# A change to a kernel

A Trainium2 kernel in Tile. Each change is traced through the code before it is run; then its result is given, and at the end why.

## The inputs

From the reference program:

~~~python
D_MODEL = 1024
BATCH = 1
SEQ = 2048
DEPTH = 1
DEC_BATCH = 1
DEC_SEQ = 64
PAST_LEN = 1024
CHUNK = 64
HEAD_DIM = 64
SB_WIDTH = D_MODEL // 2
SB_HEADS = SB_WIDTH // HEAD_DIM
POOL_WIDTH = D_MODEL // 4
POOL_WINDOWS = (2, 4, 8, 16)
POOL_GROUPS = len(POOL_WINDOWS)
POOL_GROUP_DIM = POOL_WIDTH // POOL_GROUPS
POOL_STATE = max(POOL_WINDOWS) - 1
XA_WIDTH = D_MODEL // 4
XA_HEADS = 4
XA_HEAD_DIM = XA_WIDTH // XA_HEADS
N_MEM = 256
MIX_WIDTH = SB_WIDTH + POOL_WIDTH + XA_WIDTH
IN_SIZES = (SB_WIDTH, SB_WIDTH, SB_WIDTH, SB_WIDTH, POOL_WIDTH, POOL_WIDTH, XA_WIDTH, XA_WIDTH)
IN_WIDTH = sum(IN_SIZES)
IN_SPLITS = tuple(int(i) for i in np.cumsum(IN_SIZES)[:-1])
Q_BLOCK = 128
EPS = 1e-6
kernel_name = "stick_breaking_pool_memory_hybrid_step"
_drawn_inputs = setup_inputs
def setup_inputs(seed: int = 0) -> dict:
    key = jax.random.key(seed)
    ks = jax.random.split(key, 17)
    def nrm(k, shape, s=1.0):
        return s * jax.random.normal(k, shape, jnp.float32)
    return {
        "x_prompt": nrm(ks[0], (BATCH, SEQ, D_MODEL)),
        "x_sample": nrm(ks[1], (DEC_BATCH, DEC_SEQ, D_MODEL)),
        "cache_sb_k": nrm(ks[2], (DEPTH, DEC_BATCH, PAST_LEN, SB_HEADS, HEAD_DIM)),
        "cache_sb_v": nrm(ks[3], (DEPTH, DEC_BATCH, PAST_LEN, SB_HEADS, HEAD_DIM)),
        "state_pool": nrm(ks[4], (DEPTH, DEC_BATCH, POOL_STATE, POOL_WIDTH)),
        "cache_mem_k": nrm(ks[5], (DEPTH, DEC_BATCH, N_MEM, XA_HEADS, XA_HEAD_DIM)),
        "cache_mem_v": nrm(ks[6], (DEPTH, DEC_BATCH, N_MEM, XA_HEADS, XA_HEAD_DIM)),
        "mem_prompt": nrm(ks[7], (BATCH, N_MEM, D_MODEL)),
        "g_norm": 1.0 + nrm(ks[8], (DEPTH, D_MODEL), 0.01),
        "w_in": nrm(ks[9], (DEPTH, D_MODEL, IN_WIDTH), D_MODEL ** -0.5),
        "pool_w": nrm(ks[10], (DEPTH, POOL_GROUPS, POOL_GROUP_DIM, POOL_GROUP_DIM), POOL_GROUP_DIM ** -0.5),
        "pool_scale": 1.0 + nrm(ks[11], (DEPTH, POOL_WIDTH), 0.1),
        "g_mem": 1.0 + nrm(ks[12], (DEPTH, D_MODEL), 0.01),
        "w_mem_kv": nrm(ks[13], (DEPTH, D_MODEL, 2 * XA_WIDTH), D_MODEL ** -0.5),
        "w_out": nrm(ks[14], (DEPTH, MIX_WIDTH, D_MODEL), MIX_WIDTH ** -0.5),
        "g_final": 1.0 + nrm(ks[15], (D_MODEL,), 0.01),
    }
def setup_inputs(seed=0):
    import zlib
    import numpy as np
    out = dict(_drawn_inputs(seed))
    spreads = {}
    factors = {'cache_sb_k': 5.24, 'state_pool': 3.14, 'g_norm': 5.838, 'g_mem': 5.747, 'g_final': 5.696}
    for name, (base, spread) in spreads.items():
        noise = np.random.default_rng([zlib.crc32(name.encode()), seed]).standard_normal(out[name].shape)
        drawn = base * np.exp(spread * noise) if base else spread * noise
        out[name] = __import__('jax').numpy.asarray(drawn.astype(out[name].dtype))
    for name, factor in factors.items():
        out[name] = (out[name] * factor).astype(out[name].dtype)
    return out
~~~

## The kernel

This version passes the check below.

~~~python
from contextlib import ExitStack
import concourse.bass as bass
import concourse.tile as tile
from concourse import mybir
from concourse.masks import make_identity
from concourse._compat import with_exitstack
F32 = mybir.dt.float32
F32R = mybir.dt.float32r
BF16 = mybir.dt.bfloat16
I32 = mybir.dt.int32
AF = mybir.ActivationFunctionType
ALU = mybir.AluOpType
AX = mybir.AxisListType
PSUM = bass.MemoryType.PSUM
DRAM = bass.MemoryType.DRAM
P = 128
D = 1024
T = 2048
TS = 64
PAST = 1024
NMEM = 256
KT = D // P
HIST = 15
WINDOWS = (2, 4, 8, 16)
EPS = 1e-6
NB = T // 512
UNIT = 256
NK = PAST + TS
NKB = PAST // P
Q0, K0, V0, G0, U0, GP0, QX0, GX0 = 0, 4, 8, 12, 16, 18, 20, 22
LO, HI = slice(0, 64), slice(64, P)
def f(ap):
    return ap.bitcast(F32)
@with_exitstack
def tile_hybrid_step(
    ctx: ExitStack,
    tc: tile.TileContext,
    x_prompt: bass.AP,
    x_sample: bass.AP,
    cache_sb_k: bass.AP,
    cache_sb_v: bass.AP,
    state_pool: bass.AP,
    cache_mem_k: bass.AP,
    cache_mem_v: bass.AP,
    mem_prompt: bass.AP,
    g_norm: bass.AP,
    w_in: bass.AP,
    pool_w: bass.AP,
    pool_scale: bass.AP,
    g_mem: bass.AP,
    w_mem_kv: bass.AP,
    w_out: bass.AP,
    g_final: bass.AP,
    y_prompt: bass.AP,
    y_sample: bass.AP,
    sb_k_prompt: bass.AP,
    sb_v_prompt: bass.AP,
    pool_prompt: bass.AP,
    mem_k_prompt: bass.AP,
    mem_v_prompt: bass.AP,
    sb_k_sample: bass.AP,
    sb_v_sample: bass.AP,
    pool_sample: bass.AP,
):
    nc = tc.nc
    V, A, G, PE = nc.vector, nc.scalar, nc.gpsimd, nc.tensor
    dma, store = nc.sync.dma_start, nc.gpsimd.dma_start
    x_rows = x_prompt[0]
    xs_rows = x_sample[0]
    win = w_in[0]
    wout = w_out[0]
    wmem = w_mem_kv[0]
    k_new = sb_k_prompt[0, 0].rearrange("t h d -> t (h d)")
    v_new = sb_v_prompt[0, 0].rearrange("t h d -> t (h d)")
    ks_new = sb_k_sample[0, 0].rearrange("t h d -> t (h d)")
    vs_new = sb_v_sample[0, 0].rearrange("t h d -> t (h d)")
    mk_new = mem_k_prompt[0, 0].rearrange("t h d -> t (h d)")
    mv_new = mem_v_prompt[0, 0].rearrange("t h d -> t (h d)")
    const = ctx.enter_context(tc.tile_pool(name="const", bufs=1))
    dram = ctx.enter_context(tc.tile_pool(name="dram", bufs=1, space=DRAM))
    stat = ctx.enter_context(tc.tile_pool(name="stat", bufs=4))
    edge = const.tile([P, 512], F32, name="edge")
    ident = edge[:, 384:]
    make_identity(nc, ident)
    G.memset(edge[:, :384], 0.0)
    k_d = [dram.tile([P, NB, 2, 512], F32, name=f"k_d{p}") for p in range(4)]
    q_d = [dram.tile([P, NB, 2, 512], F32, name=f"q_d{p}") for p in range(4)]
    qx_d = [dram.tile([P, 2, T], F32, name=f"qx_d{p}") for p in range(2)]
    dv_d = [dram.tile([P, NB, 4, P], F32, name=f"dv_d{p}") for p in range(4)]
    vt_d = [dram.tile([P, T], F32, name=f"vt_d{p}") for p in range(4)]
    sg_d = [dram.tile([P, T], F32, name=f"sg_d{p}") for p in range(6)]
    wo_d = [dram.tile([P, 2, D], F32, name=f"wo_d{c}") for c in range(8)]
    mix_d = [dram.tile([P, 8, 512], F32, name=f"mix_d{n}") for n in range(NB)]
    mix_s = const.tile([P, 8, TS], F32, name="mix_s")
    zs = const.tile([P, 24, TS], F32, name="zs")
    eps = const.tile([P, 1], F32, name="eps")
    V.memset(eps, EPS)
    def inverse_rms(total, n):
        v = stat.tile([P, n], F32, name="nr_v")
        V.tensor_scalar(v, total, 1.0 / D, EPS, ALU.mult, ALU.add)
        half = stat.tile([P, n], I32, name="nr_half")
        V.tensor_single_scalar(half, v.bitcast(I32), 1, op=ALU.logical_shift_right)
        y = stat.tile([P, n], F32, name="nr_y")
        V.tensor_scalar(y.bitcast(I32), half, -1.0, float(0x5F3759DF), ALU.mult, ALU.add)
        t = stat.tile([P, n], F32, name="nr_t")
        for _ in range(3):
            V.scalar_tensor_tensor(t, y, -0.5, v, ALU.mult, ALU.mult)
            V.tensor_tensor(t, t, y, ALU.mult)
            V.scalar_tensor_tensor(y, t, 1.5, y, ALU.add, ALU.mult)
        return y
    def root_of(total, n):
        root = stat.tile([P, n], F32, name="nr_root")
        A.activation(root, total, AF.Sqrt, bias=eps, scale=1.0 / D)
        v = stat.tile([P, n], F32, name="nr_v")
        V.tensor_scalar(v, total, 1.0 / D, EPS, ALU.mult, ALU.add)
        y = stat.tile([P, n], F32, name="nr_y")
        V.reciprocal(y, root)
        t = stat.tile([P, n], F32, name="nr_t")
        V.scalar_tensor_tensor(t, y, -0.5, v, ALU.mult, ALU.mult)
        V.tensor_tensor(t, t, y, ALU.mult)
        V.scalar_tensor_tensor(y, t, 1.5, y, ALU.add, ALU.mult)
        return y
    def softmax(s, rows, out):
        n = s.shape[1]
        m = stat.tile([P, 2], F32, name="sm_m")
        V.tensor_reduce(m[:rows, :n], s, AX.X, ALU.max)
        V.tensor_scalar(m[:rows, :n], m[:rows, :n], -1.0, None, ALU.mult)
        z = stat.tile([P, 2], F32, name="sm_z")
        for j in range(n):
            A.activation(
                out[:, j], s[:, j], AF.Exp, bias=m[:rows, j : j + 1], accum_out=z[:rows, j : j + 1]
            )
        zi = stat.tile([P, 2], F32, name="sm_zi")
        V.reciprocal(zi[:rows, :n], z[:rows, :n])
        for j in range(n):
            V.tensor_scalar(out[:, j], out[:, j], zi[:rows, j : j + 1], None, ALU.mult)
    def join(av, out, odd):
        own, other = (HI, LO) if odd else (LO, HI)
        A.copy(out[own], av[other])
        V.tensor_tensor(out[own], av[own], out[own], ALU.add)
    TURN = 3
    class Block:
        def __init__(self, a, j):
            self.a, self.j = a, j
            p, room = a["p"], a["room"]
            self.K = room("K").rearrange("p (a t) -> p a t", a=2)
            dma(f(self.K), k_d[p][:, j])
            self.V = f(room("V")).rearrange("p (b d) -> p b d", b=4)
            dma(self.V, dv_d[p][:, j])
            self.diag = j == a["s"]
            self.later, a["c"] = a["c"], [None] * 4
        def weigh(self, i):
            a, K, room = self.a, self.K, self.a["room"]
            n = P * (i + 1) if self.diag else 512
            w = max(n, 256)
            at = slice(P * i, P * i + P)
            z = room("z")
            for part, keys in ((0, 0), (0, 1), (1, 0)):
                for h, rows in enumerate((LO, HI)):
                    PE.matmul(
                        z[:, h, :w], a["q"][rows, part, at], K[rows, keys, :w],
                        start=(part == keys == 0), stop=(part == 1),
                    )
            c = room("c").rearrange("p (h t) -> p h t", h=2)
            A.activation(c[:, :, :n], z[:, :, :n], AF.Sigmoid, scale=-1.0)
            for h in range(2):
                cc = c[:, h, :n][:, ::-1]
                if self.diag:
                    V.tensor_tensor_scan(cc, cc, edge[:, 512 - n :][:, ::-1], 0.0, ALU.mult, ALU.max)
                else:
                    V.tensor_tensor_scan(cc, cc, cc, self.later[i][:, h, 0:1], ALU.mult, ALU.bypass)
            a["c"][i] = c
        def turn(self, kb, between):
            room = self.a["room"]
            i0 = kb if self.diag else 0
            turned = []
            for h in range(2):
                pt = room("pt").rearrange("p (i q) -> p i q", i=4)
                for i in range(i0, 4):
                    PE.transpose(pt[:, i], self.cs[i][:, h, kb * P : kb * P + P], ident)
                w = room("w").rearrange("p (i q) -> p i q", i=4)
                A.copy(w[:, i0:], pt[:, i0:])
                turned.append(w)
            between()
            return kb, i0, turned
        def gather(self, kb, i0, turned):
            a, j = self.a, self.j
            room, p, s = a["room"], a["p"], a["s"]
            if self.diag and kb == 0:
                a["av"] = room("av")
            for h, rows in enumerate((LO, HI)):
                PE.matmul(
                    a["av"][rows, i0 * P :], self.V[:, kb, rows], turned[h][:, i0:],
                    start=(self.diag and kb == 0), stop=(j == 0 and kb == 3),
                )
            if j == 0 and kb == 0:
                cols = slice(512 * s, 512 * s + 512)
                a["vt"], a["sg"] = room("vt"), room("sg")
                dma(a["vt"], vt_d[p][:, cols])
                dma(a["sg"], sg_d[p][:, cols])
            if j == 0 and kb == 3:
                o = room("o")
                V.tensor_tensor(o, a["av"], a["vt"], ALU.add)
                G.tensor_tensor(o, o, a["sg"], ALU.mult)
                store(mix_d[s][:, p], o)
    class Stream:
        def __init__(self, more):
            self.halves, self.pieces, self.credit = [], [], 0.0
            self.rate, self.more = 0.0, more
        def step(self, block, g):
            t = len(self.halves)
            self.halves.append((block, g))
            self.credit += self.rate
            self.run(self.credit - 2.0)
            turned = []
            b, old = self.halves[t - TURN] if t >= TURN else (None, 0)
            if b is not None:
                turned = [b.turn(2 * old + k, lambda: self.run(1.0)) for k in range(2)]
            if block is not None:
                for i in (2 * g, 2 * g + 1):
                    block.weigh(i)
                if g == 1:
                    block.cs = block.a["c"]
            for what in turned:
                b.gather(*what)
            self.credit = min(self.credit, 6.0)
        def run(self, n):
            n = min(n, self.credit)
            while n >= 1.0 and self.piece():
                n -= 1.0
                self.credit -= 1.0
        def piece(self):
            if not self.pieces:
                self.pieces += self.more()
            if self.pieces:
                thunk = self.pieces.pop(0)
                if thunk is not None:
                    thunk()
                    return True
            return False
        def finish(self):
            for _ in range(TURN):
                self.step(None, 0)
        def attention(self, s, room, before):
            t = 0
            for p in range(4):
                q = room("q").rearrange("p (a t) -> p a t", a=2)
                dma(f(q), q_d[p][:, s])
                a = dict(s=s, p=p, q=q, c=None, room=room)
                for j in range(s, -1, -1):
                    block = Block(a, j)
                    for g in range(2):
                        before(t)
                        self.step(block, g)
                        t += 1
    class Slots:
        def __init__(self):
            self.now, self.work = 0, []
        def after(self, delay, thunk):
            self.work.append((self.now + delay, thunk))
        def tick(self):
            self.now += 1
            for entry in [w for w in self.work if w[0] <= self.now]:
                self.work.remove(entry)
                entry[1]()
        def finish(self):
            while self.work:
                self.tick()
    rings = {}
    slots, ROWS, XSLOTS = Slots(), 2, (1, 7, 13, 16, 17, 20)
    hpool = ctx.enter_context(tc.tile_pool(name="hpool", bufs=1))
    wpool = ctx.enter_context(tc.tile_pool(name="wpool", bufs=2))
    ps_acc = ctx.enter_context(tc.tile_pool(name="ps_acc", bufs=2, space=PSUM))
    ps_t = ctx.enter_context(tc.tile_pool(name="ps_t", bufs=2, space=PSUM))
    last_scope = ctx.enter_context(ExitStack())
    ps_x = last_scope.enter_context(tc.tile_pool(name="ps_x", bufs=1, space=PSUM))
    ps_last = last_scope.enter_context(tc.tile_pool(name="ps_last", bufs=1, space=PSUM))
    sizes = [512, 512, 512, 512 + TS]
    hh = [hpool.tile([P, KT, sizes[n]], F32R, tag=f"hh{n}", name=f"hh{n}") for n in range(NB)]
    hl = [hpool.tile([P, KT, sizes[n]], F32R, tag=f"hl{n}", name=f"hl{n}") for n in range(NB - 1)]
    mscope = ctx.enter_context(ExitStack())
    mpool = mscope.enter_context(tc.tile_pool(name="mpool", bufs=1))
    mks = [mpool.tile([P, NMEM], F32R, name=f"mks{h}") for h in range(4)]
    mvs = [mpool.tile([P, 2, 4, 64], F32R, name=f"mvs{p}") for p in range(2)]
    scope = mscope.enter_context(ExitStack())
    norm = scope.enter_context(tc.tile_pool(name="norm", bufs=2))
    st = st0 = scope.enter_context(tc.tile_pool(name="st0", bufs=2))
    def normed(rows, n, gains, name, then=None):
        xts = [norm.tile([P, D], F32, tag="xt", name=f"xt_{name}{i}", bufs=4) for i in range(len(rows))]
        total = stat.tile([P, 2], F32, name="total")
        if n < P:
            V.memset(total, 1.0)
        for i, (xt, src) in enumerate(zip(xts, rows)):
            dma(xt[:n], src)
            if then:
                then()
            sq = ps_last.tile([P, D], F32, tag="acc3", name=f"sq_{name}")
            A.activation(sq[:n], xt[:n], AF.Square, accum_out=total[:n, i : i + 1])
        m = len(rows)
        r = root_of(total[:, :m], m)
        for i, xt in enumerate(xts):
            V.scalar_tensor_tensor(xt[:n], xt[:n], r[:n, i : i + 1], gains[:n], ALU.mult, ALU.mult)
        return xts
    def to_columns(xt, n, hi, lo, at, half):
        pt = ps_t.tile([P, 4, P], F32, tag="pt", name="pt_x")
        for j in range(4):
            k = 4 * half + j
            PE.transpose(pt[:, j, :n], xt[:n, k * P : (k + 1) * P], ident[:n, :n])
        h, l = (t[:, 4 * half : 4 * half + 4, at : at + n] for t in (hi, lo))
        A.copy(h, pt[:, :, :n])
        V.tensor_tensor(l, pt[:, :, :n], f(h), ALU.subtract)
    order = [QX0, QX0 + 1, GX0, GX0 + 1, U0, GP0, U0 + 1, GP0 + 1]
    order += [c0 + p for c0 in (K0, V0, Q0) for p in range(4)] + [G0, G0 + 1]
    loaded = {}
    def load_ahead():
        if order:
            c = order.pop(0)
            loaded[c] = split_weights(win[:, c * P : (c + 1) * P].rearrange("(k p) m -> p k m", p=P), wpool)
    def chunk_of(c):
        while c not in loaded:
            load_ahead()
        return loaded.pop(c)
    def split_weights(src, pool):
        wr = wpool.tile([P, KT, P], F32, tag="wr", name="wr", bufs=1)
        dma(wr, src)
        return split(wr, pool)
    def split(wr, pool):
        wh = pool.tile([P, KT, P], F32R, tag="wh", name="wh")
        wl = pool.tile([P, KT, P], F32R, tag="wl", name="wl")
        V.tensor_copy(wh, wr)
        for ks, e in ((slice(0, 4), V), (slice(4, 8), G if st is st0 else V)):
            e.tensor_tensor(wl[:, ks], wr[:, ks], f(wh[:, ks]), ALU.subtract)
        return wh, wl
    def multiply(out, w, hi, lo, k):
        wh, wl = w
        PE.matmul(out, wh[:, k], hi, start=(k == 0), stop=False)
        PE.matmul(out, wh[:, k], lo, start=False, stop=False)
        PE.matmul(out, wl[:, k], hi, start=False, stop=(k == KT - 1))
    def projection(w, n, chunk):
        if n < NB - 1:
            acc = rings["acc"][0].rearrange("p (a b) -> p a b", a=2) if rings else ps_acc.tile([P, 2, 256], F32, tag="acc", name="acc")
            parts = [(acc.rearrange("p a b -> p (a b)"), slice(0, 512))]
        else:
            acc = ps_last.tile([P, 2, 512], F32, tag="acc3", name="acc3")
            parts = [(acc[:, 0, :256], slice(0, 256)), (acc[:, 1, : 256 + TS], slice(256, 512 + TS))]
        def piece(k):
            for out, cols in parts:
                multiply(out, w, hh[n][:, k, cols], hl[n][:, k, cols], k)
            if k == KT - 1 and n == NB - 1:
                A.copy(zs[:, chunk], acc[:, 1, 256 : 256 + TS])
            return acc[:, :, :256]
        return [lambda k=k: piece(k) for k in range(KT)]
    def project(w, n, chunk):
        for piece in projection(w, n, chunk):
            acc = piece()
            slots.tick()
        return acc
    def halves(t):
        return t.rearrange("p (a b) -> p a b", a=2)
    def rows_of(src, out, n_tiles):
        pt = ps_t.tile([P, 4, P], F32, tag="pt", name="pt_r")
        for j in range(n_tiles):
            PE.transpose(pt[:, j], src[:, j * P : (j + 1) * P], ident)
        rt = st.tile([P, n_tiles, P], F32, tag="rt", name="rt", bufs=1)
        A.copy(rt[:, :n_tiles], pt[:, :n_tiles])
        store(out.rearrange("(j p) c -> p j c", p=P), rt[:, :n_tiles])
        return rt
    def split_values(rt, vv, n):
        r4 = rt[:, :n].rearrange("p n (h d) -> p n h d", h=2)
        V.tensor_copy(vv[:, :n, 0::3], r4)
        G.tensor_tensor(vv[:, :n, 1:3], r4, f(vv[:, :n, 0::3]), ALU.subtract)
    scratch = hpool.tile([P, KT, sizes[3]], F32, tag="hl3", name="scratch").rearrange("p k m -> p (k m)")
    mh, ml = hh[3][:, :, :NMEM], hh[3][:, :, NMEM : 2 * NMEM]
    gm = scratch[:, 3 * D : 4 * D]
    gn = norm.tile([P, D], F32, name="gn", bufs=1)
    root_of(eps, 1)
    def mem_chunk(c):
        src = wmem[:, c * P : (c + 1) * P].rearrange("(k p) m -> p k m", p=P)
        raw = scratch[:, (c % 3) * D : (c % 3 + 1) * D].rearrange("p (k m) -> p k m", k=KT)
        dma(raw, src)
        w = split(raw, wpool)
        acc = ps_acc.tile([P, 512], F32, tag="acc", name="acc_m")
        for k in range(KT):
            multiply(acc[:, :NMEM], w, mh[:, k], ml[:, k], k)
        zf = st.tile([P, NMEM], F32, tag="zf", name="zf")
        A.copy(zf, acc[:, :NMEM])
        p = c % 2
        if c < 2:
            even, odd = mks[2 * p], mks[2 * p + 1]
            A.copy(even[LO], acc[LO, :NMEM])
            A.copy(odd[HI], acc[HI, :NMEM])
            V.tensor_tensor(even[HI], acc[LO, :NMEM], f(even[LO]), ALU.subtract)
            V.tensor_tensor(odd[LO], acc[HI, :NMEM], f(odd[HI]), ALU.subtract)
            return lambda: rows_of(zf, mk_new[:, p * P : (p + 1) * P], 2)
        return lambda: split_values(rows_of(zf, mv_new[:, p * P : (p + 1) * P], 2), mvs[p], 2)
    def norm_group(n):
        pieces = []
        for t in range(4 * n, 4 * n + 4, 2):
            xts = []
            def piece(i, half, t=t, xts=xts):
                if not xts:
                    xts += normed([x_rows[u * P : (u + 1) * P, :] for u in (t, t + 1)], P, gn, f"x{t}_")
                to_columns(xts[i], P, hh[n], hl[n], ((t + i) % 4) * P, half)
            pieces += [lambda i=i, half=half, piece=piece: piece(i, half) for i in range(2) for half in range(2)]
        return pieces
    def norm_sample():
        (xt,) = normed([xs_rows], TS, gn, "s")
        for half in range(2):
            to_columns(xt, TS, hh[3], hl[3], 512, half)
    def tokens(n):
        return slice(512 * n, 512 * n + 512)
    def gate(acc, out):
        A.activation(out, acc, AF.Sigmoid)
        V.tensor_tensor(out, acc, out, ALU.mult)
    def queries(acc, n, c):
        q = st.tile([P, 2, 512], F32R, tag="s", name="q")
        hi, lo = halves(q[:, 0]), halves(q[:, 1])
        A.activation(hi, acc, AF.Copy, scale=0.125)
        V.scalar_tensor_tensor(lo, acc, 0.125, f(hi), ALU.mult, ALU.subtract)
        store(q_d[c][:, n] if c < 4 else qx_d[c - 4][:, :, tokens(n)], f(q))
    def gates(acc, n, c):
        sg = st.tile([P, 512], F32, tag="zf", name="sg")
        gate(acc, halves(sg))
        store(sg_d[c][:, tokens(n)], sg)
    def keys(acc, n, p):
        zf = st.tile([P, 512], F32, tag="zf", name="zf")
        V.tensor_copy(halves(zf), acc)
        k = st.tile([P, 2, 512], F32R, tag="s", name="k")
        A.copy(halves(k[:, 0]), acc)
        G.tensor_tensor(k[:, 1], zf, f(k[:, 0]), ALU.subtract)
        store(k_d[p][:, n], f(k))
        slots.after(ROWS, lambda: rows_of(zf, k_new[tokens(n), p * P : (p + 1) * P], 4))
    def values(acc, n, p):
        zv = st.tile([P, 1 + 512], F32, tag="zf", name="zv")
        if n:
            V.tensor_copy(zv[:, 0:1], last_values[0][:, 512:])
        else:
            V.memset(zv[:, 0:1], 0.0)
        last_values[:] = [zv]
        A.copy(halves(zv[:, 1:]), acc)
        store(vt_d[p][:, tokens(n)], zv[:, 1:])
        two = st.tile([P, 2, 512], F32, tag="s", name="dv")
        dz, dr = two[:, 0], two[:, 1].rearrange("p (j c) -> p j c", j=4)
        G.tensor_tensor(dz, zv[:, :512], zv[:, 1:], ALU.subtract)
        def rows():
            rows_of(zv[:, 1:], v_new[tokens(n), p * P : (p + 1) * P], 4)
            pt = ps_t.tile([P, 4, P], F32, tag="pt", name="pt_d")
            for j in range(4):
                PE.transpose(pt[:, j], dz[:, j * P : (j + 1) * P], ident)
            A.copy(dr, pt)
            store(dv_d[p][:, n], dr)
        slots.after(ROWS, rows)
    last_values = []
    mxs = normed([mem_prompt[0, :P, :]], P, gm, "m0", lambda: dma(gm, g_mem[0:1, :].broadcast_to([P, D])))
    mxs += normed([mem_prompt[0, P:, :]], P, gm, "m1")
    for t in range(2):
        for half in range(2):
            to_columns(mxs[t], P, mh, ml, t * P, half)
    dma(gn, g_norm[0:1, :].broadcast_to([P, D]))
    turns = norm_group(0)
    rest = None
    for c in range(4):
        later = mem_chunk(c)
        for _ in range(2):
            turns.pop(0)()
        if rest:
            rest()
        rest = later
    w2 = [chunk_of(QX0), chunk_of(QX0 + 1)]
    rest()
    hl.append(hpool.tile([P, KT, sizes[3]], F32R, tag="hl3", name="hl3"))
    for n in range(NB):
        turns = norm_group(n + 1) if n + 1 < NB else []
        for p in range(2):
            pieces = projection(w2[p], n, QX0 + p)
            for k, piece in enumerate(pieces):
                acc = piece()
                if k % 2 and turns:
                    turns.pop(0)()
            queries(acc, n, 4 + p)
            if n == NB - 1 and p == 0:
                load_ahead()
        if n == 2:
            norm_sample()
    scope.close()
    st = scope.enter_context(tc.tile_pool(name="st1", bufs=2))
    wsplit = scope.enter_context(tc.tile_pool(name="wsplit", bufs=1))
    def split_out(c):
        src = wout[c * P : (c + 1) * P, :].rearrange("p (k m) -> p k m", k=KT)
        for i, part in enumerate(split_weights(src, wsplit)):
            store(wo_d[c][:, i], f(part.rearrange("p k m -> p (k m)")))
    for p in range(2):
        w = chunk_of(GX0 + p)
        for n in range(NB):
            gates(project(w, n, GX0 + p), n, 4 + p)
            if n == 0:
                load_ahead()
            if n == 2:
                split_out(p)
    counts = st.tile([P, 2, 16], F32, name="counts", bufs=1)
    pw = st.tile([P, 2, P], F32, name="pw", bufs=1)
    V.memset(pw, 0.0)
    psc = st.tile([P, 2], F32, name="psc", bufs=1)
    for c in range(2):
        for j in range(2):
            w, rows = WINDOWS[2 * c + j], slice(64 * j, 64 * j + 64)
            for i in range(16):
                V.memset(counts[rows, c, i : i + 1], 1.0 / min(i + 1, w))
            dma(pw[rows, c, 64 * j : 64 * j + 64], pool_w[0, 2 * c + j])
        dma(psc[:, c : c + 1], pool_scale[0, c * P : (c + 1) * P].rearrange("(p o) -> p o", o=1))
    def pooled(u, c, n, first):
        out = st.tile([P, 512], F32, tag="pl", name="pooled", bufs=4)
        s = u
        width = 1
        for j in range(2):
            rows = slice(64 * j, 64 * j + 64)
            w = WINDOWS[2 * c + j]
            while width < w:
                nxt = st.tile([P, HIST + 512], F32, tag=f"ps{width.bit_length() % 2}", name="psum_w", bufs=1)
                a = 2 * width - 1
                act = slice(0, P) if j == 0 else rows
                G.tensor_tensor(
                    nxt[act, a : HIST + n], s[act, a : HIST + n],
                    s[act, a - width : HIST + n - width], ALU.add,
                )
                s, width = nxt, 2 * width
            V.scalar_tensor_tensor(
                out[rows, :n], s[rows, HIST : HIST + n], 1.0 / w, u[rows, HIST : HIST + n],
                ALU.mult, ALU.subtract,
            )
            if first:
                t = stat.tile([P, 16], F32, name="pfirst")
                V.tensor_tensor(t[rows], s[rows, HIST : HIST + 16], counts[rows, c], ALU.mult)
                V.tensor_tensor(out[rows, :16], t[rows], u[rows, HIST : HIST + 16], ALU.subtract)
        return out
    def pool_mix(pl, c, n, gates, out):
        po = ps_t.tile([P, 512], F32, tag="pt", name="po")
        PE.matmul(po[:, :n], pw[:, c], pl[:, :n], start=True, stop=True)
        V.scalar_tensor_tensor(out, po[:, :n], psc[:, c : c + 1], gates, ALU.mult, ALU.mult)
    def sample_pool(c, last):
        cols = slice(c * P, (c + 1) * P)
        hist = st.tile([P, P], F32, tag="ht", name="hist")
        dma(hist[:HIST], state_pool[0, 0, :, cols])
        u = st.tile([P, HIST + 512], F32, tag="u", name="u_s")
        def last_rows(src, out):
            pt = ps_t.tile([P, 512], F32, tag="pt", name="pt_h")
            PE.transpose(pt[:HIST, :P], src, ident)
            ht = st.tile([P, P], F32, tag="ht", name="ht")
            A.copy(ht[:HIST], pt[:HIST, :P])
            store(out[0, 0, :, cols], ht[:HIST])
        def inputs():
            pt = ps_t.tile([P, 512], F32, tag="pt", name="pt_hs")
            PE.transpose(pt[:, :HIST], hist[:HIST], ident[:HIST, :HIST])
            A.copy(u[:, :HIST], pt[:, :HIST])
            V.tensor_copy(u[:, HIST : HIST + TS], zs[:, U0 + c])
            pl = pooled(u, c, TS, False)
            sg = st.tile([P, 512], F32, tag="zf", name="sg_ps")
            gate(zs[:, GP0 + c], sg[:, :TS])
            slots.after(7, lambda: pool_mix(pl, c, TS, sg[:, :TS], mix_s[:, 4 + c]))
            slots.after(2, lambda: last_rows(u[:, TS : TS + HIST], pool_sample))
        slots.after(1, lambda: last_rows(last[:, 512:], pool_prompt))
        slots.after(5, inputs)
    for c in range(2):
        w = chunk_of(U0 + c)
        last, pls = None, []
        for n in range(NB):
            acc = project(w, n, U0 + c)
            u = st.tile([P, HIST + 512], F32, tag="u", name="u")
            if last is None:
                V.memset(u[:, :HIST], 0.0)
            else:
                V.tensor_copy(u[:, :HIST], last[:, 512:])
            A.copy(halves(u[:, HIST:]), acc)
            last = u
            if n == 0:
                load_ahead()
            if n == 2:
                split_out(2 + 3 * c)
            pls.append(pooled(u, c, 512, n == 0))
        w = chunk_of(GP0 + c)
        for n in (3, 0, 1, 2):
            acc = project(w, n, GP0 + c)
            sg = st.tile([P, 512], F32, tag="zf", name="sg_p")
            gate(acc, halves(sg))
            mx = st.tile([P, 512], F32, tag="mx", name="mx_p")
            pool_mix(pls[n], c, 512, sg, mx)
            if n == 3:
                load_ahead()
            if n % 2:
                split_out(3 + 3 * c + n // 2)
            store(mix_d[n][:, 4 + c], mx)
            if n == 0:
                sample_pool(c, last)
    slots.finish()
    scope.close()
    st = scope.enter_context(tc.tile_pool(name="st2", bufs=2))
    xa = mscope.enter_context(tc.tile_pool(name="xa", bufs=1))
    def cross_loads(p, u):
        cols = slice(UNIT * u, UNIT * u + UNIT)
        qx = []
        for j in range(2):
            q = xa.tile([P, 2, UNIT], F32R, tag=f"q{j}", name="qx", bufs=2)
            src = qx_d[p][HI if j else LO, :, cols]
            dma(f(q), src.unsqueeze(0).broadcast_to([2] + list(src.shape)))
            qx.append(q)
        sg = xa.tile([P, UNIT], F32, tag="sg", name="sg_x", bufs=2)
        dma(sg, sg_d[4 + p][:, cols])
        return qx, sg
    def cross(p, u, loads):
        qx, sg = loads
        pr, turned = [None] * 2, [None] * 2
        o = xa.tile([P, UNIT], F32, tag="ox", name="ox")
        def scores(i):
            q = slice(P * i, P * i + P)
            s = ps_x.tile([P, 2, NMEM], F32, tag="x", name="sx")
            for j in range(2):
                PE.matmul(s[:, j], qx[j][:, 0, q], mks[2 * p + j], start=True, stop=False)
                PE.matmul(s[:, j], qx[j][:, 1, q], mks[2 * p + j], start=False, stop=True)
            pr[i] = xa.tile([P, 2, NMEM], F32, tag=f"pr{i}", name="pr")
            softmax(s, P, pr[i])
        def turn(j):
            pt = ps_t.tile([P, 2, 2, P], F32, tag="pt", name="pt_p")
            for b in range(2):
                for i in range(2):
                    PE.transpose(pt[:, b, i], pr[i][:, j, b * P : (b + 1) * P], ident)
            ph = xa.tile([P, 2, UNIT], F32R, tag="ph", name="ph")
            pl = xa.tile([P, 2, UNIT], F32R, tag="plo", name="plo")
            ptf = pt.rearrange("p b i q -> p b (i q)")
            A.copy(ph, ptf)
            V.tensor_tensor(pl, ptf, f(ph), ALU.subtract)
            turned[j] = ph, pl
        def gather(j):
            av = ps_x.tile([P, 512], F32, tag="y", name="avx")
            ph, pl = turned[j]
            for b in range(2):
                mv = mvs[p][:, b, 2 * j : 2 * j + 2].rearrange("p a d -> p (a d)")
                PE.matmul(av[:, :UNIT], mv, ph[:, b], start=(b == 0), stop=False)
                PE.matmul(av[:, :UNIT], mv, pl[:, b], start=False, stop=(b == 1))
            join(av[:, :UNIT], o, j)
            if j:
                G.tensor_tensor(o, o, sg, ALU.mult)
                store(mix_d[u // 2][:, 6 + p, UNIT * (u % 2) : UNIT * (u % 2) + UNIT], o)
        for delay, stage, i in zip(XSLOTS, (scores, scores, turn, gather, turn, gather), (0, 1, 0, 0, 1, 1)):
            slots.after(delay, lambda stage=stage, i=i: stage(i))
    crosses = [(p, u) for p in range(2) for u in range(T // UNIT)]
    loads = cross_loads(*crosses[0])
    def next_cross():
        def ahead():
            nonlocal loads
            if crosses:
                loads = cross_loads(*crosses[0])
        cross(*crosses.pop(0), loads)
        slots.after(12, ahead)
    for make, c0 in ((keys, K0), (values, V0)):
        for p in range(4):
            w = chunk_of(c0 + p)
            for n in range(NB):
                if n % 2 == 0:
                    next_cross()
                make(project(w, n, c0 + p), n, p)
                if n == 0:
                    load_ahead()
    slots.finish()
    mscope.close()
    scope = ctx.enter_context(ExitStack())
    st = scope.enter_context(tc.tile_pool(name="st3", bufs=2))
    sp = scope.enter_context(tc.tile_pool(name="sp", bufs=1))
    def sample_rows(c, name):
        rows = sp.tile([P, P], F32, tag=name, name=name)
        pt = ps_t.tile([P, 4, P], F32, tag="pt", name="pt_z")
        PE.transpose(pt[:TS, 0], zs[:, c], ident)
        A.copy(rows[:TS], pt[:TS, 0])
        return rows
    def diagonal_queries(c):
        qb = sp.tile([P, P], F32, tag="qb", name="qb")
        G.memset(qb, 0.0)
        V.tensor_scalar(qb[LO, LO], zs[LO, c], 0.125, None, ALU.mult)
        V.tensor_scalar(qb[HI, HI], zs[HI, c], 0.125, None, ALU.mult)
        return qb
    def weights_out(w, n, vals, out, delay):
        acc, turned = [], {}
        def turn(g):
            pt = ps_t.tile([P, 4, P], F32, tag="pt", name="pt_w")
            rows, m = vals(g).shape[0], min(4, n - g)
            for i in range(m):
                at = (g + i) * P
                PE.transpose(pt[:rows, i], w[:, at : at + rows], ident)
            turned[g] = sp.tile([P, 4, P], F32, tag="wt", name="wt_s", bufs=2)
            V.tensor_copy(turned[g][:rows, :m], pt[:rows, :m])
        def gather(g):
            if not g:
                acc.append(ps_x.tile([P, 512], F32, tag="y", name="o_s"))
            o = acc[0]
            for i in range(min(4, n - g)):
                v = vals(g + i)
                PE.matmul(o[:, :P], v, turned[g][: v.shape[0], i], start=(g + i == 0), stop=(g + i == n - 1))
            if g + 4 >= n:
                for rows in (LO, HI):
                    V.tensor_copy(out[rows], o[rows, rows])
        for i, g in enumerate(range(0, n, 4)):
            slots.after(delay + 2 * i, lambda g=g: turn(g))
            slots.after(delay + 2 * i + 2, lambda g=g: gather(g))
    def sample_pair(p):
        cols = slice(P * p, P * p + P)
        krow = sample_rows(K0 + p, "krow")
        vrow = sample_rows(V0 + p, "vrow")
        store(ks_new[:, cols], krow[:TS])
        store(vs_new[:, cols], vrow[:TS])
        ck = sp.tile([P, NKB, P], F32, tag="ck", name="ck")
        cv = sp.tile([P, NKB, P], F32, tag="cv", name="cv")
        for dst, src in ((ck, cache_sb_k), (cv, cache_sb_v)):
            dma(dst, src[0, 0].rearrange("(b p) h d -> p b (h d)", p=P)[:, :, cols])
        kt = sp.tile([P, NK], F32, tag="kt", name="kt")
        r = sp.tile([P, NK + 1], F32, tag="r", name="r_s")
        b = sp.tile([P, NK], F32, tag="b", name="b_s")
        def keys_turned(g):
            pt = ps_t.tile([P, 4, P], F32, tag="pt", name="pt_ck")
            for j in range(4):
                PE.transpose(pt[:, j], ck[:, 4 * g + j], ident)
            A.copy(kt[:, 512 * g : 512 * g + 512].rearrange("p (j q) -> p j q", j=4), pt)
        V.tensor_copy(kt[:, PAST:], zs[:, K0 + p])
        qb = []
        def scores(a):
            w = min(512, NK - a)
            z = ps_x.tile([P, 512], F32, tag="x", name="z_s")
            PE.matmul(z[:, :w], qb[0], kt[:, a : a + w], start=True, stop=True)
            A.activation(r[:, a : a + w], z[:, :w], AF.Sigmoid, scale=-1.0)
            A.activation(b[:, a : a + w], z[:, :w], AF.Sigmoid)
        def weights():
            V.memset(r[:, NK:], 1.0)
            for rows in (LO, HI):
                for t, fill in ((r, 1.0), (b, 0.0)):
                    G.affine_select(t[rows, PAST:NK], t[rows, PAST:NK], [[-1, TS]], ALU.is_gt, fill, base=0, channel_multiplier=1)
            rr = r[:, :NK][:, ::-1]
            V.tensor_tensor_scan(rr, rr, b, 1.0, ALU.mult, ALU.bypass)
            G.tensor_tensor(b, b, r[:, 1:], ALU.mult)
        slots.after(4, lambda: qb.append(diagonal_queries(Q0 + p)))
        slots.after(4, lambda: keys_turned(0))
        slots.after(5, lambda: keys_turned(1))
        for i in range(3):
            slots.after(7 + 2 * i, lambda i=i: scores(512 * i))
        slots.after(11, weights)
        weights_out(b, NKB + 1, lambda kb: cv[:, kb] if kb < NKB else vrow[:TS], mix_s[:, p], 20)
    def sample_cross(p):
        cols = slice(P * p, P * p + P)
        ck = sp.tile([P, 2, P], F32, tag="ck", name="cmk")
        cv = sp.tile([P, 2, P], F32, tag="cv", name="cmv")
        for dst, src in ((ck, cache_mem_k), (cv, cache_mem_v)):
            dma(dst, src[0, 0].rearrange("(b p) h d -> p b (h d)", p=P)[:, :, cols])
        kt = sp.tile([P, NMEM], F32, tag="kt", name="ktm")
        qb = diagonal_queries(QX0 + p)
        pr = sp.tile([P, 1, NMEM], F32, tag="b", name="pr_s")
        def keys_turned():
            pt = ps_t.tile([P, 4, P], F32, tag="pt", name="pt_cm")
            for j in range(2):
                PE.transpose(pt[:, j], ck[:, j], ident)
            A.copy(kt.rearrange("p (j q) -> p j q", j=2), pt[:, :2])
        def scores():
            s = ps_x.tile([P, 512], F32, tag="x", name="s_s")
            PE.matmul(s[:, :NMEM], qb, kt, start=True, stop=True)
            softmax(s[:, :NMEM].rearrange("p (o n) -> p o n", o=1), P, pr)
        slots.after(8, keys_turned)
        slots.after(10, scores)
        weights_out(pr[:, 0], 2, lambda kb: cv[:, kb], mix_s[:, 6 + p], 14)
    for p in range(2):
        slots.after((2, 15)[p], lambda p=p: sample_cross(p))
    for p in range(4):
        slots.after((30, 54, 78, 102)[p], lambda p=p: sample_pair(p))
    for p in range(4):
        w = chunk_of(Q0 + p)
        for n in (3, 0, 1, 2):
            queries(project(w, n, Q0 + p), n, p)
            if n == 3:
                load_ahead()
    slots.finish()
    ws = [chunk_of(G0), chunk_of(G0 + 1)]
    scope.close()
    st = ctx.enter_context(tc.tile_pool(name="st4", bufs=2))
    wg = ctx.enter_context(tc.tile_pool(name="wg", bufs=2))
    for c in (G0 + 2, G0 + 3):
        ws.append(split_weights(win[:, c * P : (c + 1) * P].rearrange("(k p) m -> p k m", p=P), wg))
    for n in (3, 0):
        for p in range(4):
            gates(project(ws[p], n, G0 + p), n, p)
    for c0, m0, m in ((G0, 0, 4), (GX0, 6, 2)):
        sg = st.tile([P, 4, TS], F32, tag="sgs", name="sg_s", bufs=1)
        gate(zs[:, c0 : c0 + m], sg[:, :m])
        V.tensor_tensor(mix_s[:, m0 : m0 + m], mix_s[:, m0 : m0 + m], sg[:, :m], ALU.mult)
    ring = ctx.enter_context(tc.tile_pool(name="ring", bufs=1))
    def place(name, dtype):
        n = int(name[-1])
        return hpool.tile([P, KT, sizes[n]], dtype, tag=name, name=f"at_{name}").rearrange("p k m -> p (k m)")
    def cut(t, at, *sizes):
        out = []
        for n in sizes:
            out.append(t[:, at : at + n])
            at += n
        return out
    h3, l3 = place("hh3", F32R), place("hl3", F32)
    h0, l0 = place("hh0", F32R), place("hl0", F32)
    last_scope.close()
    ps_z = ctx.enter_context(tc.tile_pool(name="ps_z", bufs=1, space=PSUM))
    more_c = [ring.tile([P, 1024], F32, name=f"more_c{i}") for i in range(1)]
    more_w = ring.tile([P, 3 * 512], F32, name="more_w")
    ends = ring.tile([P, 6 * 512], F32, name="ends")
    rings.update({
        "K": cut(h3, 0, 1024, 1024, 1024) + cut(h0, 0, 1024),
        "q": cut(h3, 3072, 1024) + cut(h0, 1024, 1024),
        "V": cut(h3, 4096, 512) + cut(h0, 2048, 512, 512, 512, 512),
        "c": cut(l3, 0, 1024, 1024, 1024, 1024) + cut(l0, 0, 1024, 1024, 1024, 1024) + more_c,
        "w": cut(l3, 4096, 512) + cut(more_w, 0, 512, 512, 512),
        "o": cut(ends, 0, 512, 512),
        "vt": cut(ends, 1024, 512, 512),
        "sg": cut(ends, 2048, 512, 512),
        "z": [ps_z.tile([P, 2, 512], F32, name=f"z{i}") for i in range(2)],
        "av": [ps_acc.tile([P, 512], F32, tag="acc", name="av")],
        "acc": [ps_acc.tile([P, 512], F32, tag="acc", name="acc2")],
    })
    def room(name):
        if name == "pt":
            return ps_t.tile([P, 512], F32, tag="pt", name="pt")
        rings[name].append(rings[name].pop(0))
        return rings[name][-1]
    wo = {}
    def wo_part(c, part):
        return wo[(c // 4, part)][:, D * (c % 4) : D * (c % 4) + D]
    loads = []
    def weights_out_at(half):
        for i, part in enumerate("hl"):
            wo[half, part] = place(f"h{part}{half + 1}", F32R)
            for c in range(4 * half, 4 * half + 4):
                loads.append(lambda c=c, i=i, part=part: dma(f(wo_part(c, part)), wo_d[c][:, i]))
    def tokens_done():
        weights_out_at(1)
        wo["gf"], wo["sq"] = (wg.tile([P, D], F32, tag="wh", name=n) for n in ("gf", "sq"))
        loads.append(lambda: dma(wo["gf"], g_final.rearrange("(o d) -> o d", o=1).broadcast_to([P, D])))
    class Rows:
        def __init__(self, t):
            self.n = n = TS if t is None else P
            if t is None:
                self.m, x_src, self.y_dst = mix_s, xs_rows, y_sample[0]
            else:
                rows = slice(t * P, (t + 1) * P)
                x_src, self.y_dst = x_rows[rows, :], y_prompt[0, rows, :]
                self.m = wpool.tile([P, KT, P], F32, tag="wr", name="m", bufs=1)
                dma(self.m, mix_d[t // 4][:, :, (t % 4) * P : (t % 4) * P + P])
            self.xt = wg.tile([P, D], F32, tag="wl", name="xo")
            dma(self.xt[:n], x_src)
            self.mh = wpool.tile([P, KT, P], F32R, tag="wh", name="mh")
            self.ml = self.mh[:, :, TS:] if t is None else wpool.tile([P, KT, P], F32R, tag="wl", name="ml")
            self.total = stat.tile([P, 2], F32, name="total_o")
            if n < P:
                V.memset(self.total, 1.0)
            self.parts = 4
        def split(self):
            if self.parts:
                self.parts -= 1
                k = KT // 4
                c = slice(k * self.parts, k * self.parts + k)
                m, mh, ml = (t[:, c, : self.n] for t in (self.m, self.mh, self.ml))
                A.copy(mh, m)
                G.tensor_tensor(ml, m, f(mh), ALU.subtract)
        def piece(self, half, c):
            n, xt = self.n, self.xt
            cols = slice(512 * half, 512 * half + 512)
            if c == 0:
                self.acc = room("z")[:, half] if done else room("acc")
            k = KT - 1 - c
            out, mh, ml = self.acc, self.mh[:, k], self.ml[:, k]
            wh, wl = wo_part(k, "h")[:, cols], wo_part(k, "l")[:, cols]
            passes = [(out, mh, wh), (out, ml, wh)][: 2 if n == P else 1] + [(out[:n], mh[:, :n], wl)]
            if c == 7:
                passes.reverse()
            for i, (o, m, w) in enumerate(passes):
                PE.matmul(o, m, w, start=(c == i == 0), stop=(c == 7 and i == len(passes) - 1))
            if c == 7:
                for i in range(0, P, n):
                    V.tensor_tensor(xt[:n, cols], out[i : i + n], xt[:n, cols], ALU.add)
                A.activation(wo["sq"][:n, cols], xt[:n, cols], AF.Square, accum_out=self.total[:n, half : half + 1])
        def finish(self):
            n, xt = self.n, self.xt
            total = stat.tile([P, 1], F32, name="total_s")
            V.tensor_tensor(total, self.total[:, 0:1], self.total[:, 1:2], ALU.add)
            r = (root_of if done else inverse_rms)(total, 1)
            for half in range(2):
                cols = slice(512 * half, 512 * half + 512)
                V.scalar_tensor_tensor(xt[:n, cols], xt[:n, cols], r[:n], wo["gf"][:n, cols], ALU.mult, ALU.mult)
                if done:
                    store(self.y_dst[:, cols], xt[:n, cols])
            if not done:
                store(self.y_dst, xt[:n])
    following, settled, SETTLED = [], [], 3
    def follow():
        if ready and not following:
            following.append(Rows(ready.pop(0)))
    def output_rows():
        if len(settled) >= SETTLED:
            follow()
        if not following:
            return []
        rows = following.pop()
        while rows.parts:
            rows.split()
        pieces = []
        for half in range(2):
            for c in range(KT):
                def piece(half=half, c=c):
                    rows.piece(half, c)
                    i = KT * half + c
                    if i == 1:
                        follow()
                    elif i > 3 and (i - 1) % 3 == 0 and following:
                        following[0].split()
                    if i == 15:
                        rows.finish()
                pieces.append(piece)
                if c == KT - 1 and not done:
                    pieces.append(None)
        return pieces
    ready, done = [], False
    left = [(n, p) for n in (1, 2) for p in range(4)]
    def more():
        if not left:
            return output_rows()
        n, p = left.pop(0)
        pieces = projection(ws[p], n, G0 + p)
        last = pieces.pop()
        def end():
            gates(last(), n, p)
            if p == 3:
                (None, lambda: weights_out_at(0), tokens_done)[n]()
        return pieces + [end, None]
    stream = Stream(more)
    for s in range(NB):
        stream.rate = ((8 * KT + 16) / 8, (4 * 2 * KT + 8) / 14, (5 * 2 * KT) / 22, (4 * 2 * KT) / 30)[s]
        def before(t):
            for load in loads[:2]:
                load()
            if "gf" in wo and not loads:
                settled.append(t)
                if len(settled) == SETTLED:
                    ready.append(None)
            del loads[:2]
            if s and t == TURN + 2:
                ready.extend(range(4 * (s - 1), 4 * s))
        stream.attention(s, room, before)
    stream.finish()
    done = True
    ready.extend(range(T // P - 4, T // P))
    while stream.piece():
        pass
_INS = [
    "x_prompt", "x_sample", "cache_sb_k", "cache_sb_v", "state_pool", "cache_mem_k", "cache_mem_v",
    "mem_prompt", "g_norm", "w_in", "pool_w", "pool_scale", "g_mem", "w_mem_kv", "w_out", "g_final",
]
_OUTS = [
    (1, T, D), (1, TS, D), (1, 1, T, 8, 64), (1, 1, T, 8, 64), (1, 1, HIST, 256),
    (1, 1, NMEM, 4, 64), (1, 1, NMEM, 4, 64), (1, 1, TS, 8, 64), (1, 1, TS, 8, 64), (1, 1, HIST, 256),
]
def kernel(**inputs):
    import numpy as np
    import concourse.bacc as bacc
    from concourse.bass_utils import run_bass_kernel_spmd
    nc = bacc.Bacc("TRN2", target_bir_lowering=False, num_devices=1)
    arrays, args = {}, []
    for name in _INS:
        a = np.ascontiguousarray(inputs[name])
        arrays[f"in_{name}_dram"] = a
        args.append(
            nc.dram_tensor(f"in_{name}_dram", a.shape, mybir.dt.from_np(a.dtype), kind="ExternalInput").ap()
        )
    for i, shape in enumerate(_OUTS):
        args.append(nc.dram_tensor(f"out_{i}_dram", shape, F32, kind="ExternalOutput").ap())
    with tile.TileContext(nc) as tc:
        tile_hybrid_step(tc, *args)
    r = run_bass_kernel_spmd(nc, [arrays], core_ids=[0])
    return tuple(r.results[0][f"out_{i}_dram"] for i in range(len(_OUTS)))
~~~

## The check

Each version is built for the chip and then run in the instruction-level simulator with its race detector on. The run must end, and the outputs must be finite and agree with the reference within bounds. A version can fail by a data race, a semaphore race, a deadlock, NaN or inf, wrong values, a read of memory that it has not written, or a refusal by the build. The simulator fills memory that was never written with NaN and refuses most reads of bytes that still belong to an earlier tile. Tile gives a tile its slot at its first write; tiles of one tag take their slots in the order in which the code first writes them, while other ready work may be reordered; a deadlock over slots is found when the kernel is built.

## Change 1, to the kernel above

~~~diff
--- before.py
+++ after.py
@@ -170,18 +170,20 @@
                 else:
                     V.tensor_tensor_scan(cc, cc, cc, self.later[i][:, h, 0:1], ALU.mult, ALU.bypass)
             a["c"][i] = c
-        def turn(self, kb, between):
+        def turn(self, kb):
             room = self.a["room"]
             i0 = kb if self.diag else 0
+            pts = [room("pt").rearrange("p (i q) -> p i q", i=4) for _ in range(2)]
+            for i in range(i0, 4):
+                for pair in ((LO, HI), (HI, LO)):
+                    for h, rows in enumerate(pair):
+                        c = self.cs[i][rows, h, kb * P : kb * P + P]
+                        PE.transpose(pts[h][:, i, rows], c, ident[rows, rows])
             turned = []
-            for h in range(2):
-                pt = room("pt").rearrange("p (i q) -> p i q", i=4)
-                for i in range(i0, 4):
-                    PE.transpose(pt[:, i], self.cs[i][:, h, kb * P : kb * P + P], ident)
+            for pt in pts:
                 w = room("w").rearrange("p (i q) -> p i q", i=4)
                 A.copy(w[:, i0:], pt[:, i0:])
                 turned.append(w)
-            between()
             return kb, i0, turned
         def gather(self, kb, i0, turned):
             a, j = self.a, self.j
@@ -211,16 +213,16 @@
             t = len(self.halves)
             self.halves.append((block, g))
             self.credit += self.rate
-            self.run(self.credit - 2.0)
             turned = []
             b, old = self.halves[t - TURN] if t >= TURN else (None, 0)
-            if b is not None:
-                turned = [b.turn(2 * old + k, lambda: self.run(1.0)) for k in range(2)]
-            if block is not None:
-                for i in (2 * g, 2 * g + 1):
-                    block.weigh(i)
-                if g == 1:
-                    block.cs = block.a["c"]
+            for k in range(2):
+                if b is not None:
+                    turned.append(b.turn(2 * old + k))
+                if block is not None:
+                    block.weigh(2 * g + k)
+            if block is not None and g == 1:
+                block.cs = block.a["c"]
+            self.run(self.credit)
             for what in turned:
                 b.gather(*what)
             self.credit = min(self.credit, 6.0)
~~~

### Trace

1. The diff, hunk by hunk.
- Hunk 1, `turn`: the `between` argument and call go. Two `ps_t` tiles of tag "pt" are now taken up front as `pts`. The full 128-row transposes become 64-row ones, `PE.transpose(pts[h][:, i, rows], c, ident[rows, rows])`, with `c = self.cs[i][rows, h, ...]`. Both `A.copy` calls into ring "w" follow all the transposes.
- Hunk 2, `step`: the early `self.run(self.credit - 2.0)` goes. `turn` and `weigh` alternate over k. One `self.run(self.credit)` stands before the gathers. This touches rings "c", "w", "z", "acc" and the issue order.

2. Are the values right? `enumerate((LO, HI))` gives (h0, LO), (h1, HI). `enumerate((HI, LO))` gives (h0, HI), (h1, LO). All four head and row pairs are covered for each i. The input is [64, 128], on partitions 0..63 or 64..127. The output `pts[h][:, i, rows]` is [128, 64], the columns of the same queries. `ident[HI, HI]` is a 64×64 identity on partitions 64..127, so both operands start on the same partition. The Trainium skill, TensorE page, requires the row tile position to match the operands' start partition, at 0/32/64/96, and 0 and 64 both qualify. The assembled `pt[:, i]` equals the old full transpose, and `A.copy` reads only i ≥ i0, all of it written.

3. Do slots deadlock? `ps_t` has bufs=2, and both `pts` are first written in code order, 0 then 1. The next `turn` needs both slots, which are released by this turn's two `A.copy` calls. Those copies depend only on the transposes and on the "w" ring buffers. Pieces run in the stream use `room("acc")`, not "pt". Two slots suffice, so no cycle forms.

4. Ring "w" has 1 + 3 = 4 buffers. One step makes two turns of two `room("w")` each, so all 4 are taken. The gathers of that step are traced before the next step's copies. That is 4 live buffers in 4 places.

5. Ring "c" has 4 + 4 + 1 = 9 buffers. Step t writes allocations 2t (k=0) and 2t+1 (k=1), and allocation x overwrites x−9. Block m owns allocations 4m..4m+3 from steps 2m and 2m+1. It is turned at steps 2m+3 (kb 0, 1) and 2m+4 (kb 2, 3).
- m=0, step 3: the writes are 6 and 7, both into fresh buffers.
- m=0, step 4, order: turn(kb=2), weigh 8 (fresh), turn(kb=3), weigh 9, which overwrites 0. The last read of allocation 0 comes before that write.
- Middle, m=5, step 13: writes 26 and 27 overwrite 17 and 18, which belong to block 4. Block 4's last turn was at step 12.
- m=5, step 14: turn(2), then 28 overwrites 19 (block 4), turn(3), then 29 overwrites 20, the first buffer of block 5, after its last read.
- Last block: `finish` runs three steps with `block` None, so they only read.
- `self.later[i]` is allocation x−4, which is five allocations short of reuse.
The ninth buffer is exactly the margin the new interleave needs. `block.cs` is still set at g == 1, two steps before the first turn.

6. The piece schedule. `run(self.credit)` spends the credit at one point in the step. Pieces write `rings["acc"][0]`, while gathers write `a["av"]`, the other `ps_acc` tile. Does `sg_d[p]` for block s get stored before `dma(a["sg"], ...)` reads it?
- For s=0 the rate is 80/8 = 10. Each item of `left` is 7 + 1 pieces and a None, and a None ends that step's `run`. So at most one item completes per step.
- The eight steps of s=0 each start with at least 10 credit. They finish all eight items, (1,0) through (2,3), before s=1 starts.
- `tokens_done` therefore runs at step 7. `place` for hh2 and hl2 follows the last projection in trace order.
- `ready.extend` fires at t == 5 of s ≥ 1. The last store to `mix_d[s-1]` is traced at t = 2, three steps after the last half. That order is unchanged.
- Rows left over are drained by `while stream.piece()`. A None is only appended while `not done`. A None left in `self.pieces` at the end would stop that loop early. For s=3 the rate is 64/30 ≈ 2.13 over 32 + 3 steps, about 74 credits against 64 pieces plus any backlog. The backlog is not settled by this count, so this stays a secondary possibility.

7. PSUM banks in the new transposes. Each `pts[h]` is [128, 512] fp32, exactly one 2 KiB bank. Call them A = `pts[0]` and B = `pts[1]`. For i = i0 the PE order is:
- (1) row tile 0, bank A, columns 128i..128i+63;
- (2) row tile 64, bank B, columns 128i+64..128i+127;
- (3) row tile 64, bank A, columns 128i+64..128i+127;
- (4) row tile 0, bank B, columns 128i..128i+63.
For i+1 the pattern repeats, so (5) is row tile 0 into A. Every output spans all 128 partitions, which is all four quadrants. Bank A is written from tiles 0, 64, 0, 64 at (1), (3), (5), (7). Bank B is written from tiles 64 and 0 at (2) and (4).

8. Is (3) ordered behind (1)? The Trainium skill, PSUM page, states that different row tiles may not access one bank at the same time and that software must synchronise them. It records error 1004 for two TensorE writes from different row tiles into one bank and quadrant at 4 or more columns, and these writes have 64. The TensorE page of the skill says matmuls start and end in program order but that different row tiles run concurrently. Queue order alone therefore does not finish (1) before (3) starts. Tile gives two TensorE instructions queue order only. Instruction (2) sits between them on the tile of (3), but no semaphore ties the completion of (1) to (3). The gap is open.

9. The nearest existing case is `weigh`. There LO always writes `z[:, 0]` and HI always writes `z[:, 1]`, 512 fp32 each, so each row tile keeps its own bank. In `gather`, both matmuls contract over all 128 rows and differ only in output quadrants. Neither place mixes row tiles in a bank, whereas the new `turn` does so on every call.

10. Forecast. Shapes, slots and rings close, and the operand positions are legal, so the build is expected to accept the kernel. The first `turn` comes at step 3 (s=0, p=0, kb=0, i0=0). It issues writes from row tiles 0 and 64 into bank A with nothing ordering them, and this holds on every schedule. That ranks first, as a PSUM bank conflict between the transposes. A build-time refusal of the same pattern ranks second, and the leftover-None risk of step 6 ranks third. A pass would need the detector to count the interposed transpose (2) as enough separation.

Verdict before the run: it fails with a data race (chance of passing: 27 in 100).

### Result

The version failed with a data race.

~~~text
PsumBankConflict: PSUM bank conflict (core 0): PE WRITE(pt_6673) and the earlier PE WRITE(pt_6673) both use PSUM bank 3, partitions 0-31, and nothing orders them: the earlier instruction is PE instruction #3759 and engine PE is only synchronized with PE instructions through #3746. PSUM collision: two Tensor Engine matmuls from different row tiles (stationary operands at SBUF partitions 0 and 64, tiling mode 64x128) write the same PSUM bank quadrant (partitions 0-127 and 0-127) without ordering. The PE array runs different row tiles of one tiling mode concurrently; on trn2 this is NRT error 1004 (PSUM_COLLISION) at 4 or more fp32 columns per matmul and silently wrong sums at 1-2 columns.
Prior Instruction I-6675 :  PE Matmult out=[dt.float32@pt_6673_set:[[512, 128], [1, 64]]] in=[dt.float32@edge_63_set+384:[[512, 64], [1, 64]], dt.float32@at_hl3_6514_set:[[4608, 64], [1, 128]]] start_tensor_calc=True stop_tensor_calc=True is_transpose=True tile_size=(64, 128) tile_position=(0, 0) 
Current Instruction I-6677 :  PE Matmult out=[dt.float32@pt_6673_set+64:[[512, 128], [1, 64]]] in=[dt.float32@edge_63_set+33216:[[512, 64], [1, 64]], dt.float32@at_hl3_6514_set+294912:[[4608, 64], [1, 128]]] start_tensor_calc=True stop_tensor_calc=True is_transpose=True tile_size=(64, 128) tile_position=(64, 0) 
~~~

## Trying a fix

Step 8 found it: I-6675 (tile position (0, 0)) and I-6677 ((64, 0), offset +64) are its (1) and (3), both into `pt_6673`, bank 3. The repair tried here chooses the bank by row tile and the columns by head, and the copies must then regroup heads.

~~~diff
--- before.py
+++ after.py
@@ -179,9 +179,10 @@
                     for h, rows in enumerate(pair):
                         c = self.cs[i][rows, h, kb * P : kb * P + P]
-                        PE.transpose(pts[h][:, i, rows], c, ident[rows, rows])
+                        PE.transpose(pts[rows is HI][:, i, (LO, HI)[h]], c, ident[rows, rows])
             turned = []
-            for pt in pts:
+            for cols in (LO, HI):
                 w = room("w").rearrange("p (i q) -> p i q", i=4)
-                A.copy(w[:, i0:], pt[:, i0:])
+                for rows, pt in zip((LO, HI), pts):
+                    A.copy(w[:, i0:, rows], pt[:, i0:, cols])
                 turned.append(w)
             return kb, i0, turned
~~~

`pts[0]` now receives only row tile 0 and `pts[1]` only row tile 64; each `w` takes its head's columns from both. A slot changes row tile only after the copies that read it. Rings and slot counts stay. The hidden risk is step 6's leftover None: recounting credits, row 11 ends in the first `finish` step and nothing is left over. A pass is likely. Chance of passing: 87 in 100.

The patched version passed the check.

The run confirms the patch, though not on a chip: with the bank set by row tile, the conflict is gone and the outputs agree. It cures the fault and adds no waiting between the two row tiles. The split transposes, the interleave of `turn` and `weigh` and the single `run` all stay. Each `turn` gives up two copies for four half-width ones. Choosing the bank by row tile is one repair, not the only one that the rule allows: ordering the two row tiles' writes, or going back to 128-row transposes, would also have met it. The code shows no other place to mend.

## Why change 1 failed

The deciding rule is the PSUM page's, cited in step 8: different row tiles must not write one bank at once, and software must order them. Before the change these lines were safe because each transpose took all 128 rows with `ident`, a single row tile. A chip would be harmed too: that page records error 1004 at 4 or more fp32 columns, and these writes have 64.

The trace in hindsight. The forecast was right, and steps 7 and 8 decided it; the interposed transpose (2) ordered nothing. Step 8 rested on Tile giving two TensorE instructions queue order only, which the message bears out. The build accepted the kernel, which settles the refusal ranked second. Step 6 left the leftover None open. The patched version leaves `step` and the rates alone and passed; a None left for the last loop would have stopped it with rows of `y_prompt` unwritten, so none is left on this schedule.

To carry over. When a full 128-row transpose or matmul is split into row tiles at different start partitions, list the PSUM tile each instruction writes. Where two row tiles of one tiling mode would write one bank in a shared 32-partition quadrant, give each row tile its own bank, keep to a single row tile, or make the later write wait until the earlier one has completed; disjoint columns, or one more transpose or matmul of that mode placed in between, do not order them.
